# A change to a kernel

A Trainium2 kernel in Tile for eight cores. Each change is traced through the code before it is run; then its result is given, and at the end why.

## The inputs

From the reference program:

~~~python
D_MODEL = 2048
BATCH = 1
SEQ = 512
DEPTH = 1
EPS = 1e-6
HEAD_DIM = 128
GLA_HEADS = 4
GLA_DK = 64
GLA_DV = 128
GLA_GATE_RANK = 16
GLA_TAU = 16.0
GLA_CHUNK = 64
DIL_HEADS = 12
DIL_PATTERNS = ((128, 1), (512, 4), (2048, 16))
ROPE_THETA = 500000.0
ROPE_DIM = HEAD_DIM // 4
MASK_VALUE = -1e30
PEER_HEADS = 8
PEER_NKEYS = 128
PEER_NEXPERTS = PEER_NKEYS * PEER_NKEYS
PEER_QDIM = 256
PEER_TOPK = 16
PEER_TOKEN_BLOCK = 128
GLA_QK_W = GLA_HEADS * GLA_DK
GLA_V_W = GLA_HEADS * GLA_DV
DIL_W = DIL_HEADS * HEAD_DIM
MIX_W = GLA_V_W + DIL_W
IN_SPLITS = (GLA_QK_W, GLA_QK_W, GLA_V_W, GLA_GATE_RANK, GLA_GATE_RANK, GLA_V_W, DIL_W, DIL_W, DIL_W)
IN_W = sum(IN_SPLITS)
kernel_name = 'hybrid_gla_dilated_peer_encoder'
_drawn_inputs = setup_float32
def setup_float32(seed: int = 0) -> dict:
    key = jax.random.key(0)
    ks = jax.random.split(key, 16)
    f32 = jnp.float32
    def nrm(k, shape, scale):
        return jax.random.normal(k, shape, f32) * scale
    def gain(k, shape):
        return 1.0 + 0.02 * jax.random.normal(k, shape, f32)
    L = DEPTH
    return {
        'x': nrm(ks[0], (BATCH, SEQ, D_MODEL), 1.0),
        'norm1_g': gain(ks[1], (L, D_MODEL)),
        'w_in': nrm(ks[2], (L, D_MODEL, IN_W), D_MODEL ** -0.5),
        'gla_up_f': nrm(ks[3], (L, GLA_GATE_RANK, GLA_QK_W), GLA_GATE_RANK ** -0.5),
        'gla_bias_f': nrm(ks[4], (L, GLA_QK_W), 0.1),
        'gla_up_b': nrm(ks[5], (L, GLA_GATE_RANK, GLA_QK_W), GLA_GATE_RANK ** -0.5),
        'gla_bias_b': nrm(ks[6], (L, GLA_QK_W), 0.1),
        'gla_out_g': gain(ks[7], (L, GLA_V_W)),
        'q_norm_g': gain(ks[8], (L, HEAD_DIM)),
        'k_norm_g': gain(ks[9], (L, HEAD_DIM)),
        'w_out': nrm(ks[10], (L, MIX_W, D_MODEL), MIX_W ** -0.5),
        'norm2_g': gain(ks[11], (L, D_MODEL)),
        'peer_w_query': nrm(ks[12], (L, D_MODEL, PEER_HEADS * PEER_QDIM), D_MODEL ** -0.5),
        'peer_sub_keys': nrm(ks[13], (L, PEER_HEADS, 2, PEER_NKEYS, PEER_QDIM // 2), (PEER_QDIM // 2) ** -0.5),
        'peer_down': nrm(ks[14], (L, PEER_NEXPERTS, D_MODEL), D_MODEL ** -0.5),
        'peer_up': nrm(ks[15], (L, PEER_NEXPERTS, D_MODEL), PEER_HEADS ** -0.5),
    }
def setup_float32(seed=0):
    import zlib
    import numpy as np
    out = dict(_drawn_inputs(seed))
    spreads = {}
    factors = {'gla_bias_f': 3.024,
     'gla_bias_b': 2.943,
     'gla_out_g': 12.24,
     'q_norm_g': 6.661,
     'k_norm_g': 5.796,
     'norm2_g': 10.897}
    for name, (base, spread) in spreads.items():
        noise = np.random.default_rng([zlib.crc32(name.encode()), seed]).standard_normal(out[name].shape)
        drawn = base * np.exp(spread * noise) if base else spread * noise
        out[name] = jnp.asarray(drawn.astype(out[name].dtype))
    for name, factor in factors.items():
        out[name] = (out[name] * factor).astype(out[name].dtype)
    return out
def setup_inputs():
    return {k: jnp.asarray(v).astype(jnp.bfloat16) for k, v in setup_float32(0).items()}
~~~

## The kernel

This version passes the check below. Parts that the changes do not touch are left out, as marked.

~~~python
import numpy as np
from concourse import mybir
import concourse.bass as bass
BF, F16, F32 = mybir.dt.bfloat16, mybir.dt.float16, mybir.dt.float32
U16, I32 = mybir.dt.uint16, mybir.dt.int32
AL = mybir.AluOpType
AF = mybir.ActivationFunctionType
AX = mybir.AxisListType
EPS = 1e-6
DBG = []
def input_shard_spec():
    e = ("core_a", "core_b", "hbm")
# ... lines 13 to 18 left out
def _consts():
# ... lines 20 to 24 left out
    same = (a[:, None] // 64) == (a[None, :] // 64)
# ... lines 26 to 42 left out
    perm = np.zeros((128, 8, 128))
    for S_ in range(8):
        for a_ in range(16):
            perm[a_:128:32, S_, 16 * S_ + a_] = 1
    return perm.reshape(128, 1024).astype(np.float16), c16, np.ascontiguousarray(cs).astype(np.float32), T.astype(np.float32), gla, masks
def kernel(tc, ins, outs):
    nc = tc.nc
    V, S, G, PE = nc.vector, nc.scalar, nc.gpsimd, nc.tensor
    x = ins["x"][0]
    w_in = ins["w_in"][0]
    out = outs[0][0]
# ... lines 54 to 63 stand in the diff
    P = tc.sbuf_pool(name="P", bufs=1)
    PS = tc.psum_pool(name="ps", bufs=8)
    with P as p, PS as ps:
        def bank(shape=(128, 512), dt=F32, name="bk"):
            return ps.tile(list(shape), dt, name=name, tag="b")
        cons = p.tile([128, 512], F16, name="cons")
        id16, iota16, band16, dg16 = cons[:, 0:128], cons[:, 128:256], cons[:, 256:496], cons[:, 496:512]
        ident = p.tile([128, 128], F32, name="ident")
        cs = p.tile([128, 128], F32, name="cs")
        idb = p.tile([128, 128], BF, name="idb")
        mhalf = p.tile([128, 32], F32, name="mhalf")
        V.memset(mhalf[:], -0.5)
        rows = p.tile([16, 128], BF, name="rows")
        rows2 = p.tile([8, 128], BF, name="rows2")
        gcols = p.tile([128, 32], F32, name="gcols")
        rs1 = p.tile([128, 4], F32, name="rs1")
        mixT = [p.tile([128, 2, 256], F16, name=f"mixT{i}") for i in range(2)]
        wo = p.tile([128, 16, 256], BF, name="wo", tag="wo")
        wB = p.tile([128, 16, 288], BF, name="wB", tag="wB")
        wq = p.tile([128, 16, 256], BF, name="wq", tag="wq")
        xc = p.tile([128, 4, 256], BF, name="xc", tag="xc")
        keys = p.tile([128, 2, 128], BF, name="keys")
        keysT = p.tile([128, 2, 128], F16, name="keysT")
        wt = [p.tile([128, 16, 512], BF, name=f"dT{i}", tag="wt", bufs=4) for i in range(3)]
        rt = p.tile([128, 4, 2048], BF, name="rt", tag="wt", bufs=4)
        V_MULT = AL.mult
        with tc.sbuf_pool(name="E", bufs=1) as e:
            xhT = e.tile([128, 16, 512], BF, name="xhT")
            wA = e.tile([128, 16, 512], BF, name="wA")
            xtb = e.tile([128, 4, 2048], BF, name="xtb")
# ... lines 94 to 101 left out
            def wload(dst, c0, n):
                nc.sync.dma_start(out=dst, in_=w_in[:, bass.ds(c0, n)].rearrange("(k p) c -> p k c", p=128))
            isd = ((pid >> 1) | (pid >> 2)) & 1
# ... lines 105 to 107 left out
            ub = e.tile([128, 2, 2, 64], BF, name="ub")
            gq = e.tile([128, 2, 32], BF, name="gq")
            V.memset(ub[:], 0.0)
            for kq in range(4):
                for c0, off, n in ((0, pid * 128 + isd * (pid * 128 + 1056), 128), (128, pid * 128 + 256 + isd * (pid * 128 + 2336), 128), (256, pid * 0 + 1024, 32)):
                    nc.sync.dma_start(out=wB[:, 4 * kq:4 * kq + 4, c0:c0 + n], in_=w_in[512 * kq:512 * kq + 512, bass.ds(off, n)].rearrange("(k p) c -> p k c", p=128))
            for kq in range(4):
                for c0, off in ((0, pid * 256 + 512 + isd * 672), (128, pid * 256 + 640 + isd * 2080)):
                    nc.sync.dma_start(out=wA[:, 4 * kq:4 * kq + 4, c0:c0 + 128], in_=w_in[512 * kq:512 * kq + 512, bass.ds(off, 128)].rearrange("(k p) c -> p k c", p=128))
# ... lines 117 to 119 left out
            wload(wA[:, :, 256:512], pid * 256 + 1056 + isd * 3072, 256)
            for i, n in enumerate(("f", "b")):
                nc.sync.dma_start(out=ub[16 * i:16 * i + 16, :, i, :], in_=ins["gla_up_" + n][0][:, bass.ds((pid & 1) * 128, 128)].rearrange("r (h c) -> r h c", h=2))
                nc.sync.dma_start(out=ub[32:33, :, i, :], in_=ins["gla_bias_" + n][0:1, bass.ds((pid & 1) * 128, 128)].rearrange("r (h c) -> r h c", h=2))
# ... lines 124 to 126 left out
            nc.sync.dma_start(out=rows2[4:6, :], in_=ins["gla_out_g"][0:1, bass.ds((pid & 1) * 256, 256)].rearrange("o (k p) -> (o k) p", p=128))
# ... lines 128 to 130 left out
            dn, up = ins["peer_down"][0], ins["peer_up"][0]
            for i in range(3):
                nc.sync.dma_start_transpose(wt[i][:, :, :], dn[bass.ds(pid * 2048 + i * 512, 512), :])
            nc.sync.dma_start(out=wo[:], in_=ins["w_out"][0].rearrange("(k p) c -> p k c", p=128))
            nc.sync.dma_start(out=xc[:], in_=x[:, bass.ds(pid * 256, 256)].rearrange("(n p) c -> p n c", p=128))
            nc.sync.dma_start(out=wq[:], in_=ins["peer_w_query"][0].rearrange("(k p) c -> p k c", p=128))
# ... lines 137 to 143 stand in the diff
            w16B, w16A = wB[:].bitcast(F16), wA[:].bitcast(F16)
            def start():
                V.tensor_copy(out=ident[:], in_=id16)
                V.tensor_copy(out=idb[:], in_=id16)
                gb = bank([128, 32], BF, name="gb")
                PE.transpose(gb[:, 0:16], rows[0:16, :], idb[0:16, 0:16])
                V.tensor_copy(out=gcols[:, 0:16], in_=gb[:, 0:16])
                for tt in range(4):
                    for hf in range(2):
                        tb = bank([128, 8, 128], BF, name="tb")
                        for k in range(8):
                            PE.transpose(tb[:, k, :], xt[tt][:, (8 * hf + k) * 128:(8 * hf + k + 1) * 128], idb[:])
                        (S.copy if hf else V.tensor_copy)(out=xhT[:, 8 * hf:8 * hf + 8, tt * 128:(tt + 1) * 128], in_=tb[:])
                for k in range(16):
                    (G if k % 4 == 3 else V).tensor_scalar(out=w16B[:, k, :], in0=wB[:, k, :], scalar1=gcols[:, k:k + 1], scalar2=None, op0=AL.mult)
                for tt in range(4):
                    S.activation(out=xn[tt % 2], in_=xt[tt], func=AF.Square, accum_out=ss[:, tt:tt + 1])
                for k in range(16):
                    V.tensor_scalar(out=w16A[:, k, 0:256], in0=wA[:, k, 0:256], scalar1=gcols[:, k:k + 1], scalar2=None, op0=AL.mult)
                    if k == 7:
                        V.tensor_scalar(out=m1[:], in0=ss[:, 0:4], scalar1=1.0 / 2048, scalar2=EPS, op0=AL.mult, op1=AL.add)
                        G.tensor_tensor(out=rs1[:], in0=m1[:], in1=mhalf[:, 0:4], op=AL.pow)
# ... lines 166 to 175 left out
            def proj(w, n0, n1):
                acc = [bank(name="acc") for _ in range(4)]
                def step(k):
                    for tt in range(4):
                        PE.matmul(acc[tt][:, 0:n1 - n0], lhsT=xhT[:, k, tt * 128:(tt + 1) * 128], rhs=w[:, k, n0:n1], start=(k == 0), stop=(k == 15))
                def row(tt):
                    for k in range(16):
                        PE.matmul(acc[tt][:, 0:n1 - n0], lhsT=xhT[:, k, tt * 128:(tt + 1) * 128], rhs=w[:, k, n0:n1], start=(k == 0), stop=(k == 15))
                return acc, step, row
            with tc.manual_schedule():
                start()
                first, step, _ = proj(w16B, 0, 288)
                for k in range(16):
                    step(k)
            with tc.If(pid > 1) as cmp:
                with tc.manual_schedule():
                    dil(tc, nc, bank, first, xhT, w16A, w16B, rs, gain, id16, cs, T, gq, gcols, rows2, idb, mixT, mhalf)
            with cmp.Else():
                with tc.manual_schedule():
                    gla(tc, nc, bank, first, xtb, xnb, xhT, w16A, w16B, rs, gain, id16, ident, gc, mk, ub, gcols, rows2, idb, mixT, mhalf)
        with tc.sbuf_pool(name="L", bufs=1) as l:
            ms = tc.manual_schedule()
            ms.__enter__()
            mxA = p.tile([128, 8, 512], F16, name="mxA", tag="wB")
            for i in range(3):
                G.tensor_copy(out=mxA[:, i, 0:4], in_=wt[i][:, 15, 508:512])
# ... lines 202 to 208 stand in the diff
            V.tensor_scalar(out=s1[:], in0=rs1[:], scalar1=1.0, scalar2=None, op0=AL.min)
            V.tensor_tensor(out=s2[:], in0=s1[:], in1=s1[:], op=AL.mult)
            V.tensor_scalar(out=s2[:], in0=s2[:], scalar1=EPS, scalar2=None, op0=AL.mult)
            z = l.tile([128, 4, 256], F16, name="z", tag="z")
# ... lines 213 to 215 left out
            dT3 = [l.tile([128, 16, 256], BF, name=f"dT3{i}", tag=f"gA{i}") for i in range(2)]
            fbs = {}
            def turn(q):
                for hf in range(2):
                    fbs[hf] = bank([128, 8, 128], BF, name="fl")
                    for k in range(8):
                        PE.transpose(fbs[hf][:, k, :], rt[:, q, (8 * hf + k) * 128:(8 * hf + k + 1) * 128], idb[:])
            def flip(q):
                for hf in range(2):
                    fbk = bank([128, 8, 128], BF, name="fl")
                    for k in range(8):
                        PE.transpose(fbk[:, k, :], rt[:, q, (8 * hf + k) * 128:(8 * hf + k + 1) * 128], idb[:])
                    (S.copy if hf else V.tensor_copy)(out=dT3[q // 2][:, 8 * hf:8 * hf + 8, q % 2 * 128:q % 2 * 128 + 128], in_=fbk[:])
            pbs, yT = {}, {}
            ya = l.tile([128, 2, 8, 516], F16, name="ya", tag="ya")
            def wout(tt, k0, k1):
                if k0 == 0:
                    pbs[tt] = bank(name="pb")
                for k in range(k0, k1):
                    c0 = k % 2 * 256 + tt % 2 * 128
                    PE.matmul(pbs[tt][:, 0:256], lhsT=mx[tt // 2][:, k // 2, c0:c0 + 128], rhs=wo[:, k, :], start=(k == 0), stop=(k == 15))
            def xz(tt):
                V.tensor_tensor(out=x1[:, tt, :], in0=pbs[tt][:, 0:256], in1=xc[:, tt, :], op=AL.add)
                V.tensor_scalar(out=z[:, tt, :], in0=x1[:, tt, :], scalar1=s1[:, tt:tt + 1], scalar2=None, op0=AL.mult)
                S.activation(out=zj[:, tt, :], in_=x1[:, tt, :], func=AF.Square, scale=s1[:, tt:tt + 1], accum_out=sq[:, tt:tt + 1])
            def yt(tt):
                if tt % 2 == 0:
                    yT[tt // 2] = bank([128, 2, 256], F16, name="yT")
                for m in range(2):
                    PE.transpose(yT[tt // 2][:, m, tt % 2 * 128:tt % 2 * 128 + 128], z[:, tt, m * 128:(m + 1) * 128], id16)
# ... lines 246 to 251 left out
            def ygather(s):
                allx(ya[:, s], ymine[:, s], AG, "repeat")
            rho = l.tile([128, 4], F32, name="rho")
            sqa = l.tile([128, 2, 8, 2], F32, name="sqa")
            def norm2(s):
                r2 = rho[:, 2 * s:2 * s + 2]
                V.tensor_tensor(out=sqa[:, s], in0=ya[:, s, :, 512:514], in1=ya[:, s, :, 514:516], op=AL.add)
                V.tensor_reduce(out=r2, in_=sqa[:, s].rearrange("p r t -> p t r"), axis=AX.X, op=AL.add)
                V.scalar_tensor_tensor(out=r2, in0=r2, scalar=1.0 / 8, in1=s2[:, 2 * s:2 * s + 2], op0=AL.mult, op1=AL.add)
                G.tensor_tensor(out=r2, in0=r2, in1=mhalf[:, 0:2], op=AL.pow)
            upt = {}
            wu = idb[:].unsqueeze(1).to_broadcast([128, 4, 128])
            def warm(n):
# ... lines 265 to 284 stand in the diff
            wout(0, 0, 16)
            xz(0)
            wout(1, 0, 16)
            xz(1)
# ... lines 289 to 296 left out
            yt(2)
            wout(3, 8, 16)
            xz(3)
            yt(3)
# ... lines 301 to 306 stand in the diff
            sc = scc[:, 0:1024].rearrange("p (t m k) -> p t m k", t=4, m=2)
            cand = scc[:, 1024:2048].rearrange("p (t k) -> p t k", t=4)
            rhob = l.tile([128, 512], F16, name="rhob", tag="z2")
            yn = l.tile([128, 16, 512], F16, name="yn", tag="mx")
            yn4 = yn[:].rearrange("p (r m) t -> p r m t", m=2)
            def query(s):
                qbs = [bank([128, 256], name="qb") for _ in range(2)]
                for k in range(16):
                    for m in range(2):
                        PE.matmul(qbs[m][:], lhsT=wq[:, k, m * 128:(m + 1) * 128], rhs=ya[:, s, k // 2, k % 2 * 256:k % 2 * 256 + 256], start=(k == 0), stop=(k == 15))
                    if k == (8 if s else 15):
# ... lines 318 to 320 left out
                        S.copy(out=rhob[:, s * 256:(s + 1) * 256], in_=rb[:])
                for m in range(2):
                    S.copy(out=qT[:, m, s * 256:(s + 1) * 256], in_=qbs[m][:])
            def scores(s):
                for m in range(2):
                    sb = bank([128, 2, 128], name="sb")
                    for j in range(2):
                        tt = 2 * s + j
                        PE.matmul(sb[:, j, :], lhsT=qT[:, m, tt * 128:(tt + 1) * 128], rhs=keysT[:, m, :], start=True, stop=True)
                    S.copy(out=sc[:, 2 * s:2 * s + 2, m, :], in_=sb[:])
            def ynorm(s, r0=0, r1=8):
                for r in range(r0, r1):
                    (G if s == 1 and r in (2, 5) else V).tensor_tensor(
                        out=yn4[:, r, :, s * 256:(s + 1) * 256], in0=ya[:, s, r, 0:512].rearrange("p (m t) -> p m t", m=2),
# ... lines 335 to 342 stand in the diff
            ynorm(0, 4, 8)
            query(1)
            ynorm(1)
            turn(3)
            scores(1)
            for hf in range(2):
                S.copy(out=dT3[1][:, 8 * hf:8 * hf + 8, 128:256], in_=fbs[hf][:])
            upload(3)
            act = [l.tile([128, 384], F16, name=f"act{i}") for i in range(16)]
            dbk = {}
            def down(n, k0=0, k1=16):
                i = (n + 12) % 16
                if k0 == 0:
                    dbk[n] = bank(name="db")
                w = wt[i // 4][:, :, i % 4 * 128:i % 4 * 128 + 128] if i < 12 else dT3[i % 4 // 2][:, :, i % 2 * 128:i % 2 * 128 + 128]
                for k in range(k0, k1):
                    PE.matmul(dbk[n][:, 0:384], lhsT=w[:, k, :], rhs=yn[:, k, 0:384], start=(k == 0), stop=(k == 15))
                if k1 == 16:
                    S.activation(out=act[i][:], in_=dbk[n][:, 0:384], func=AF.Gelu_apprx_tanh)
# ... lines 362 to 365 left out
            gd = l.tile([128, 4, 16], F32, name="gd")
            gs = l.tile([128, 4], F32, name="gs")
            ij = l.tile([128, 2, 4, 16], U16, name="ij")
            ijf = l.tile([128, 2, 4, 16], F16, name="ijf")
# ... lines 370 to 379 stand in the diff
            perm = p.tile([128, 8, 128], F16, name="perm", tag="xc")
            nc.sync.dma_start(out=perm[:], in_=nc.inline_tensor(cp, name="c_p")[:, :].rearrange("p (a b) -> p a b", a=8))
            def top16(vals, idx, src):
                return [lambda: V.max(out=vals[:, 0:8], in_=src),
                        lambda: V.max_index(out=idx[:, 0:8], in_max=vals[:, 0:8], in_values=src),
                        lambda: V.match_replace(out=src, in_to_replace=vals[:, 0:8], in_values=src, imm_value=-1e30),
                        lambda: V.max(out=vals[:, 8:16], in_=src),
                        lambda: V.max_index(out=idx[:, 8:16], in_max=vals[:, 8:16], in_values=src)]
# ... lines 388 to 391 left out
            def topk1(tts):
                together([top16(v16[:, tt, m, :], i16[:, tt, m, :], sc[:, tt, m, :]) for tt in tts for m in range(2)])
            def topk2(tts):
                for tt in tts:
                    V.tensor_tensor(out=cand[:, tt, :].rearrange("p (a b) -> p a b", b=16),
                                    in0=v16[:, tt, 0, :].unsqueeze(2).to_broadcast([128, 16, 16]),
                                    in1=v16[:, tt, 1, :].unsqueeze(1).to_broadcast([128, 16, 16]), op=AL.add)
                together([top16(bs[:, tt, :], bp[:, tt, :], cand[:, tt, :]) for tt in tts])
            def decode(t0, t1):
                n = t1 - t0
                ts = slice(t0, t1)
                V.tensor_tensor(out=gd[:, ts], in0=bs[:, ts], in1=bs[:, ts, 0:1].to_broadcast([128, n, 16]), op=AL.subtract)
                V.tensor_tensor(out=gd[:, ts], in0=gd[:, ts], in1=rho[:, ts].unsqueeze(2).to_broadcast([128, n, 16]), op=AL.mult)
                S.activation(out=gd[:, ts], in_=gd[:, ts], func=AF.Exp)
                V.tensor_scalar(out=ij[:, 0, ts], in0=bp[:, ts], scalar1=4, scalar2=None, op0=AL.logical_shift_right)
                V.tensor_scalar(out=ij[:, 1, ts], in0=bp[:, ts], scalar1=15, scalar2=None, op0=AL.bitwise_and)
                V.tensor_copy(out=ijf[:, :, ts], in_=ij[:, :, ts])
                V.tensor_copy(out=i16f[:, ts], in_=i16[:, ts])
                for m in range(2):
                    oh = l.tile([128, 64, 16], F16, name="oh", tag="z", bufs=1)
                    ov = oh[:, 0:n * 16, :]
                    V.tensor_tensor(out=ov, in0=ijf[:, m, ts].rearrange("p t k -> p (t k)").unsqueeze(2).to_broadcast([128, n * 16, 16]),
                                    in1=iota16[:, 0:16].unsqueeze(1).to_broadcast([128, n * 16, 16]), op=AL.is_equal)
                    for t in range(n):
                        V.tensor_tensor(out=oh[:, t * 16:(t + 1) * 16, :], in0=oh[:, t * 16:(t + 1) * 16, :],
                                        in1=i16f[:, t0 + t, m, :].unsqueeze(1).to_broadcast([128, 16, 16]), op=AL.mult)
                    V.tensor_reduce(out=sel[:, ts].rearrange("p t k -> p (t k)"), in_=ov, axis=AX.X, op=AL.add)
                    V.tensor_copy(out=pay[:, ts, 32 * m:32 * m + 16], in_=sel[:, ts])
                V.tensor_reduce(out=gs[:, ts], in_=gd[:, ts], axis=AX.X, op=AL.add)
                V.reciprocal(out=gs[:, ts], in_=gs[:, ts])
                V.tensor_tensor(out=pay[:, ts, 64:80], in0=gd[:, ts], in1=gs[:, ts].unsqueeze(2).to_broadcast([128, n, 16]), op=AL.mult)
            iota8 = l.tile([128, 128, 8], F16, name="iota8", tag="z2")
            G.tensor_copy(out=iota8[:], in_=iota16.unsqueeze(2).to_broadcast([128, 128, 8]))
            topk1([3])
            topk2([3])
            decode(3, 4)
            yrep = l.tile([128, 8, 2, 8, 16], F16, name="yrep", tag="gr")
            for m in range(2):
                G.tensor_copy(out=yrep[:, :, m], in_=yn4[:, :, m, bass.ds(pid * 16 + 384, 16)].unsqueeze(2).to_broadcast([128, 8, 8, 16]))
            for i in range(3):
                down(i)
            down(3, 0, 4)
            pT = bank([128, 128], F16, name="pT3")
            PE.transpose(pT[0:96, :], pay[:, 3, :], id16)
            V.tensor_copy(out=pm3[0:96], in_=pT[0:96, :].rearrange("p (s a) -> p s a", a=16))
            pr3 = l.tile([128, 8, 16], F16, name="pr3")
            allx(pr3[:], pm3[:], AA, "rearrange")
            gpy = l.tile([128, 8192], F16, name="gpy", tag="ya")
            ybig = gpy[:, 6144:8192]
            for c in range(4):
                yp = bank([128, 4, 128], name="yp")
                for k in range(4):
                    kk = 4 * c + k
                    PE.matmul(yp[:, k, :], lhsT=yrep[:, kk // 2, kk % 2].rearrange("p r a -> p (r a)"), rhs=id16, start=True, stop=True)
                S.copy(out=ybig[:, c * 512:(c + 1) * 512], in_=yp[:].rearrange("p a b -> p (a b)"))
            topk1([0])
            down(3, 4, 16)
            px = bank([128, 96], name="px")
            PE.matmul(px[:], lhsT=pr3[0:96].rearrange("p r a -> p (r a)"), rhs=id16[0:96, 0:96], start=True, stop=True)
# ... lines 451 to 453 left out
            V.scalar_tensor_tensor(out=idx[:], in0=gat[:, 0:16], scalar=128.0, in1=gat[:, 32:48], op0=AL.mult, op1=AL.add)
            pre = l.tile([128, 16], F32, name="pre")
            gel = l.tile([128, 16], F32, name="gel")
            gD, ugs = {}, {}
            def fetch(j):
                gh = l.tile([128, 2, 2048], BF, name="gh", tag=("gB0", "gB1", "gA0", "gA1")[j % 4])
                for n in range(2):
                    a = 2 * j + n
                    gD[a] = gh[:, n, :]
                    G.indirect_dma_start(gD[a], None, dn, bass.IndirectOffsetOnAxis(ap=idx[:, a:a + 1], axis=0))
# ... lines 464 to 470 stand in the diff
                    S.activation(out=pv, in_=pv, func=AF.Copy, accum_out=pre[:, a:a + 1])
            def gate(g):
                gs4 = slice(4 * g, 4 * g + 4)
                S.activation(out=gel[:, gs4], in_=pre[:, gs4], func=AF.Gelu_apprx_tanh)
                V.tensor_tensor(out=gel[:, gs4], in0=gel[:, gs4], in1=gat[:, 64 + 4 * g:68 + 4 * g], op=AL.mult)
                V.tensor_tensor(out=cmx[:, gs4, 0:16], in0=dg16.unsqueeze(1).to_broadcast([128, 4, 16]), in1=gel[:, gs4].unsqueeze(2).to_broadcast([128, 4, 16]), op=AL.mult)
            upair = {}
            def rows_up(lo, hi):
                for n in range(lo, hi):
                    c = n % 7
                    if c < 6:
                        if c % 2 == 0:
                            upair[c // 2] = p.tile([128, 2, 2048], BF, name="ug", tag=("wo", "wq", "wB")[c // 2])
                        ugs[n] = upair[c // 2][:, c % 2, :]
# ... lines 485 to 519 stand in the diff
                o2 = [l.tile([128, 128, 8], F16, name="oh2", tag=((("ym", "z") if q % 2 else ("oi", "oj"))[n])) for n in range(2)]
                for n in (1, 0):
                    V.tensor_tensor(out=o2[n][:], in0=iota8[:], in1=ijg[:, n, q * 8:q * 8 + 8].unsqueeze(1).to_broadcast([128, 128, 8]), op=AL.is_equal)
                V.tensor_tensor(out=o2[0][:], in0=o2[0][:], in1=ijg[:, 2, q * 8:q * 8 + 8].unsqueeze(1).to_broadcast([128, 128, 8]), op=AL.mult)
                for hf in range(2):
# ... lines 525 to 529 left out
                    S.copy(out=gm[:, q // 2, :, :, a0:a0 + 4].rearrange("p s i a -> p a (s i)"), in_=gk[:])
            def gx(t):
                allx(gr[:, t], gm[:, t].rearrange("p s i a -> p s (i a)"), AA, "rearrange")
            def cmul(tt, lo=0, hi=16):
                grv = gr[:, tt].rearrange("p r (i a) -> p i r a", a=16)
                for n in range(lo, hi):
# ... lines 536 to 588 stand in the diff
                    for q in range(4):
                        PE.matmul(gbk[c][32 * q:32 * q + 32, :], lhsT=cmx[:, 4 * g + q, :], rhs=ugs[4 * g + q][:, c * 512:(c + 1) * 512], start=(g == 0), stop=(g == 3))
            ub = [bank(name="ub") for _ in range(4)]
            def mm0(n, c):
                i = (n + 12) % 16
                PE.matmul(ub[c][:], lhsT=act[i][:, 0:128], rhs=upt[i // 4][:, i % 4, c * 512:(c + 1) * 512], start=(n == 0), stop=(n == 15))
            for i in range(12):
                for c in range(4):
                    mm0(i, c)
                if i == 3:
                    gup(0)
                    rows_up(7, 11)
                    fetch(6)
                    fetch(7)
                if i == 6:
                    cmul(1)
# ... lines 605 to 618 stand in the diff
            total(12, 16)
            for c in range(4):
# ... lines 621 to 662 stand in the diff
    with tc.sbuf_pool(name="D", bufs=1) as d:
        tab = d.tile([128, 2, 4, 4, 16], F32, name="tab")
        csv = cs.rearrange("p (t c) -> p t c", c=32)
        for q in range(2):
            for n, (go, co) in enumerate(((0, 0), (16, 16), (16, 0), (0, 16))):
                G.tensor_tensor(out=tab[:, q, n], in0=csv[:, :, co:co + 16], in1=gq[:, q, go:go + 16].unsqueeze(1).to_broadcast([128, 4, 16]), op=AL.mult)
# ... lines 669 to 673 left out
        pT = [d.tile([128, 4, 512], F16, name=f"pT{h}") for h in range(2)]
        mxx = d.tile([128, 8, 4], F32, name="mxx")
        acc, tbs, pps = {}, {}, {}
        def row(n, w, c0, tt):
            if tt % 2 == 0:
                acc[n, tt // 2] = bank([128, 2, 256], name="acc")
            for k in range(16):
                PE.matmul(acc[n, tt // 2][:, tt % 2, :], lhsT=xhT[:, k, tt * 128:(tt + 1) * 128], rhs=w[:, k, c0:c0 + 256], start=(k == 0), stop=(k == 15))
        def parts(h, pr):
            if h == 0:
                return [(j, j + 1, accs[2 * pr + j][:, 0:256].unsqueeze(1)) for j in range(2)]
            return [(0, 2, acc[h, pr][:])]
        def norm(h, pr):
            sqj = d.tile([128, 4, 128], F32, name="sqj", tag="sqj", bufs=2)
            sq2 = sqj[:].rearrange("p (t b) e -> p t (b e)", t=2)
            for j0, j1, a in parts(h, pr):
                S.activation(out=sq2[:, j0:j1], in_=a, func=AF.Square)
            sv = ss[:, h, pr, :]
            V.tensor_reduce(out=sv, in_=sqj[:], axis=AX.X, op=AL.add)
            V.scalar_tensor_tensor(out=sv.rearrange("p (t q) -> p t q", t=2), in0=sv.rearrange("p (t q) -> p t q", t=2), scalar=1.0 / 128, in1=rs[:, 4 + 2 * pr:6 + 2 * pr].unsqueeze(2).to_broadcast([128, 2, 2]), op0=AL.mult, op1=AL.add)
            G.tensor_tensor(out=sv, in0=sv, in1=mhalf[:, 0:4], op=AL.pow)
        def rope(h, pr):
            sv = ss[:, h, pr, :]
            qv = qn[h][:, 2 * pr:2 * pr + 2]
            for j0, j1, a in parts(h, pr):
                n = 2 * (j1 - j0)
                V.tensor_tensor(out=qv[:, j0:j1].rearrange("p t q e -> p (t q) e"), in0=a.rearrange("p t (q e) -> p (t q) e", e=128), in1=sv[:, 2 * j0:2 * j1].unsqueeze(2).to_broadcast([128, n, 128]), op=AL.mult)
            x1, x2 = qv[:, :, :, 0:16], qv[:, :, :, 16:32]
            tv = [tab[:, :, n, 2 * pr:2 * pr + 2].rearrange("p q t c -> p t q c") for n in range(4)]
            r = [d.tile([128, 2, 2, 16], F32, name=f"r{n}", tag=f"r{n}", bufs=2) for n in range(4)]
            for n, src in enumerate((x1, x2, x2, x1)):
                V.tensor_tensor(out=r[n][:], in0=src, in1=tv[n], op=AL.mult)
            V.tensor_tensor(out=x1, in0=r[0][:], in1=r[1][:], op=AL.subtract)
            V.tensor_tensor(out=x2, in0=r[2][:], in1=r[3][:], op=AL.add)
        def flipqk(h, pr):
            if pr == 0:
                tbs[h] = accs[h][:].bitcast(F16).rearrange("p (q t) -> p q t", q=2)
            for tt in (2 * pr, 2 * pr + 1):
                for q in range(2):
                    PE.transpose(tbs[h][:, q, tt * 128:(tt + 1) * 128], qn[h][:, tt, q, :], id16)
# ... lines 714 to 737 left out
        def pv(h):
# ... lines 739 to 758 left out
        V.tensor_copy(out=gcols[:, 16:22], in_=gb2[:, 0:6])
        V.tensor_scalar(out=gp[:, 0:1], in0=gcols[:, 18:19], scalar1=128 ** -0.5, scalar2=None, op0=AL.mult)
        V.tensor_copy(out=gp[:, 1:2], in_=gcols[:, 19:20])
# ... lines 762 to 805 left out
def gla(tc, nc, bank, acc, xtb, xnb, xhT, wA, wB, rs, gain, id16, ident, gc, mk, ub, gcols, rows2, idb, mixT, mhalf):
    V, S, G, PE = nc.vector, nc.scalar, nc.gpsimd, nc.tensor
    with tc.sbuf_pool(name="Gl", bufs=1) as d:
# ... lines 809 to 824 left out
        for tt in range(4):
            V.tensor_scalar(out=gd[:, tt, :], in0=acc[tt][:, 256:288], scalar1=rs[:, tt:tt + 1], scalar2=None, op0=AL.mult)
        for tt in range(4):
# ... lines 828 to 841 left out
        for tt in range(4):
            PE.transpose(gt[0:32, tt * 128:(tt + 1) * 128], gd[:, tt, :], id16)
        V.tensor_copy(out=gdT[0:32, :], in_=gt[0:32, :])
# ... lines 845 to 857 left out
        S.activation(out=ab[:], in_=ab[:], func=AF.Exp, scale=-1.0)
        S.activation(out=ab[:], in_=ab[:], func=AF.Ln, bias=1.0)
# ... lines 860 to 897 left out
        def gate(tt):
            rb = bk[1, tt // 2][:, tt % 2, :]
            V.scalar_tensor_tensor(out=sr[:, tt, :], in0=th[:, tt, :], scalar=1.0, in1=rb, op0=AL.add, op1=AL.mult)
# ... lines 901 to 904 left out
        V.tensor_copy(out=gcols[:, 16:22], in_=gb2[:, 0:6])
        V.tensor_scalar(out=og[:], in0=gcols[:, 20:22], scalar1=0.5, scalar2=None, op0=AL.mult)
# ... lines 907 to 911 left out
        def flip(tt):
            tb = bank([128, 4, 128], F32, name="tbq")
            for h in range(2):
                PE.transpose(tb[:, h, :], qi[:, tt, h].rearrange("p d c -> p (d c)"), ident[:])
                PE.transpose(tb[:, 2 + h, :], ki[:, tt, h].rearrange("p d c -> p (d c)"), ident[:])
            V.tensor_copy(out=qT[:, :, tt * 128:(tt + 1) * 128], in_=tb[:, 0:2, :])
            S.copy(out=kT[:, :, tt * 128:(tt + 1) * 128], in_=tb[:, 2:4, :])
            S.copy(out=q16[:, :, tt * 128:(tt + 1) * 128], in_=tb[:, 0:2, :])
# ... lines 920 to 938 left out
        S.activation(out=dec[:], in_=dcb[:], func=AF.Exp)
# ... lines 940 to 964 left out
        on = d.tile([128, 4, 2, 128], F16, name="on")
# ... lines 966 to 991 left out
        def send(pr):
            tb = bank([128, 2, 256], F16, name="tbo")
            for h in range(2):
                for j in range(2):
                    PE.transpose(tb[:, h, j * 128:(j + 1) * 128], on[:, 2 * pr + j, h, :], id16)
            for h in range(2):
                if pr:
                    V.tensor_scalar(out=mixT[1][:, h, :], in0=tb[:, h, :], scalar1=og[:, h:h + 1], scalar2=None, op0=AL.mult)
                else:
                    S.activation(out=mixT[0][:, h, :], in_=tb[:, h, :], func=AF.Copy, scale=og[:, h:h + 1])
# ... lines 1002 to 1018 left out
~~~

## The check

Each version is built for the chip and then run in the instruction-level simulator with its race detector on. The run must end, and the outputs must be finite and agree with the reference within bounds. A version can fail by a data race, a semaphore race, a deadlock, NaN or inf, wrong values, a read of memory that it has not written, or a refusal by the build. The simulator fills memory that was never written with NaN and refuses most reads of bytes that still belong to an earlier tile. Tile gives a tile its slot at its first write; tiles of one tag take their slots in the order in which the code first writes them, while other ready work may be reordered; a deadlock over slots is found when the kernel is built.

## Change 1, to the kernel above

~~~diff
--- before.py
+++ after.py
@@ -54,10 +54,12 @@
     pid = nc.partition_id()
     groups = [list(range(8))]
     cp, c16, ccs, cT, cg, cm = _consts()
-    def allx(dst, src, pat, kind):
+    def allx(dst, src, pat, kind, then=None):
         with tc.collective(replica_groups=groups, shared_outs=[dst], sems=1) as cc:
             (r,) = cc.sems
             inc = cc.remote_dma_broadcast_einops(dst, src, remote_sem=r, **{kind: pat})
+            if then is not None:
+                then()
             cc.wait_inc(r, inc, acquire=[dst])
     AG = "R p f -> S p R f"
     AA = "R p S f -> S p R f"
@@ -137,7 +139,6 @@
             nc.sync.dma_start(out=keys[:], in_=ins["peer_sub_keys"][0, 0].rearrange("c k d -> k c d"))
             def rload(q):
                 nc.sync.dma_start(out=rt[:, q, :], in_=dn[bass.ds(pid * 2048 + 1536 + q * 128, 128), :])
-            rload(0)
             ss = e.tile([128, 8], F32, name="ss")
             m1 = e.tile([128, 4], F32, name="m1")
             rs = e.tile([128, 16], F32, name="rs")
@@ -202,7 +203,7 @@
             mxB = l.tile([128, 8, 512], F16, name="mxB", tag="mx")
             mx = [mxA, mxB]
             for s in range(2):
-                allx(mx[s][:], mixT[s][:].rearrange("p h t -> p (h t)"), AG, "repeat")
+                allx(mx[s][:], mixT[s][:].rearrange("p h t -> p (h t)"), AG, "repeat", None if s else lambda: G.dma_start(out=rt[:, 0, :], in_=dn[bass.ds(pid * 2048 + 1536, 128), :]))
             x1 = l.tile([128, 4, 256], F32, name="x1")
             s1 = l.tile([128, 4], F32, name="s1")
             s2 = l.tile([128, 4], F32, name="s2")
@@ -265,20 +266,19 @@
                 sb = bank(name="wm")
                 for _ in range(n):
                     PE.matmul(sb[:], lhsT=idb[:], rhs=wu, start=True, stop=True)
-            def upload(i, after=None):
+            def upload(i, after=None, eng=V):
                 u = p.tile([128, 4, 2048], BF, name=f"up{i}", tag="wt", bufs=4)
                 upt[i] = u
                 if after is not None:
-                    V.tensor_copy(out=u[:, :, 0:1], in_=after)
+                    eng.tensor_copy(out=u[:, :, 0:1], in_=after)
                 for q in range(4):
                     e0 = i * 512 + q * 128
                     nc.sync.dma_start(out=u[:, q, :], in_=up[bass.ds(pid * 2048 + e0, 128), :])
-            flip(0)
             kt = bank([128, 2, 128], BF, name="kt")
             for c in range(2):
                 PE.transpose(kt[:, c, :], keys[:, c, :], idb[:])
             V.tensor_copy(out=keysT[:], in_=kt[:])
-            warm(6)
+            warm(9)
             G.tensor_copy(out=rt[:, 1:3, 0:1], in_=mxB[:, 0:2, 0:1])
             rload(1)
             rload(2)
@@ -301,6 +301,7 @@
             ysend(1)
             norm2(0)
             ygather(1)
+            flip(0)
             flip(1)
             qT = l.tile([128, 2, 512], F16, name="qT", tag="z")
             scc = p.tile([128, 2048], F32, name="scc", tag="wB")
@@ -335,8 +336,8 @@
                         in1=rhob[:, s * 256:(s + 1) * 256].unsqueeze(1).to_broadcast([128, 2, 256]), op=AL.mult)
             query(0)
             ynorm(0, 0, 4)
+            scores(0)
             flip(2)
-            scores(0)
             norm2(1)
             V.tensor_copy(out=rt[:, 3, 0:1], in_=ya[:, 1, 0, 0:1])
             rload(3)
@@ -370,10 +371,12 @@
             i16f = l.tile([128, 4, 2, 16], F16, name="i16f")
             sel = l.tile([128, 4, 16], F32, name="sel")
             pay = l.tile([128, 4, 96], F16, name="pay")
-            pm = l.tile([128, 8, 48], F16, name="pm")
+            pms = [l.tile([128, 8, n], F16, name=f"pm{n}") for n in (16, 32)]
+            prs = [l.tile([128, 8, n], F16, name=f"pr{n}") for n in (16, 32)]
             pm3 = l.tile([128, 8, 16], F16, name="pm3")
             G.memset(pay[:], 0.0)
-            G.memset(pm[:], 0.0)
+            G.memset(pms[0][:], 0.0)
+            G.memset(pms[1][:], 0.0)
             G.memset(pm3[:], 0.0)
             cmx = l.tile([128, 16, 32], F16, name="cmx")
             G.memset(cmx[:], 0.0)
@@ -464,7 +467,7 @@
             def dots(lo, hi):
                 for a in range(lo, hi):
                     pv = gD[a].bitcast(F16)
-                    (G if a < 2 else V).tensor_tensor(out=pv, in0=gD[a], in1=ybig, op=AL.mult)
+                    V.tensor_tensor(out=pv, in0=gD[a], in1=ybig, op=AL.mult)
             def total(lo, hi):
                 for a in range(lo, hi):
                     pv = gD[a].bitcast(F16)
@@ -485,35 +488,22 @@
                     else:
                         ugs[n] = gpy[:, 4096:6144].bitcast(BF)
                     G.indirect_dma_start(ugs[n], None, up, bass.IndirectOffsetOnAxis(ap=idx[:, n:n + 1], axis=0))
-            for j in range(4):
-                fetch(j)
-            rows_up(0, 2)
-            dots(0, 2)
-            topk1([1, 2])
-            topk2([0, 1, 2])
-            decode(0, 3)
-            for i in range(4, 12):
-                down(i)
-                if i == 7:
-                    upload(0)
-            pT = bank([128, 384], F16, name="pT")
-            for tt in range(3):
-                PE.transpose(pT[0:96, tt * 128:(tt + 1) * 128], pay[:, tt, :], id16)
-            V.tensor_copy(out=pm[0:96].rearrange("p s (t a) -> p t s a", a=16), in_=pT[0:96, :].rearrange("p (t s a) -> p t s a", s=8, a=16))
-            pr = l.tile([128, 8, 48], F16, name="pr")
-            allx(pr[:], pm[:], AA, "rearrange")
-            rows_up(2, 4)
-            total(0, 2)
-            dots(2, 4)
-            down(12)
-            total(2, 4)
-            xb = [bank([128, 48], F32, name="xb") for _ in range(3)]
-            for q in range(3):
-                for r in range(8):
-                    PE.matmul(xb[q][:], lhsT=band16[32 * q:32 * q + 16, 112 - 16 * r:240 - 16 * r], rhs=pr[32 * q:32 * q + 16, r, :], start=(r == 0), stop=(r == 7))
             ijg = l.tile([128, 3, 48], F16, name="ijg")
-            for q in range(3):
-                V.tensor_copy(out=ijg[:, q, :], in_=xb[q][:])
+            def ptr(g):
+                t0, t1 = ((0, 1), (1, 3))[g]
+                pT = bank([128, 128 * (t1 - t0)], F16, name="pT")
+                for tt in range(t0, t1):
+                    PE.transpose(pT[0:96, (tt - t0) * 128:(tt - t0 + 1) * 128], pay[:, tt, :], id16)
+                V.tensor_copy(out=pms[g][0:96].rearrange("p s (t a) -> p t s a", a=16), in_=pT[0:96, :].rearrange("p (t s a) -> p t s a", s=8, a=16))
+                allx(prs[g][:], pms[g][:], AA, "rearrange")
+            def spread(g):
+                c0, c1 = ((0, 16), (16, 48))[g]
+                xb = [bank([128, c1 - c0], F32, name="xb") for _ in range(3)]
+                for q in range(3):
+                    for r in range(8):
+                        PE.matmul(xb[q][:], lhsT=band16[32 * q:32 * q + 16, 112 - 16 * r:240 - 16 * r], rhs=prs[g][32 * q:32 * q + 16, r, :], start=(r == 0), stop=(r == 7))
+                for q in range(3):
+                    V.tensor_copy(out=ijg[:, q, c0:c1], in_=xb[q][:])
             gm = gpy[:, 0:6144].rearrange("p (t s i a) -> p t s i a", t=3, s=8, i=16)
             gr = l.tile([128, 3, 8, 256], F16, name="gr", tag="gr")
             def gtok(q):
@@ -536,53 +526,71 @@
                     i = (n + 12) % 16
                     av = act[i][:, tt * 128:(tt + 1) * 128].rearrange("p (r a) -> p r a", a=16)
                     V.tensor_tensor(out=av, in0=av, in1=grv[:, i], op=AL.mult)
-            upload(1, pr[:, 0:4, 0:1])
-            down(13)
-            fetch(4)
+            fetch(0)
+            fetch(1)
+            topk2([0])
+            decode(0, 1)
+            down(4)
+            down(5)
+            ptr(0)
+            fetch(2)
+            fetch(3)
+            topk1([1, 2])
+            down(6)
+            spread(0)
+            down(7)
             gtok(0)
-            down(14)
+            down(8)
             gtok(1)
             gx(0)
-            fetch(5)
+            upload(0, gr[:, 0, 0:4, 0:1], G)
+            topk2([1, 2])
+            decode(1, 3)
+            down(9)
+            down(10)
+            ptr(1)
+            rows_up(0, 4)
+            dots(0, 2)
+            down(11)
+            total(0, 2)
+            cmul(0, 0, 12)
+            fetch(4)
+            down(12)
+            spread(1)
+            upload(1, prs[1][:, 0:4, 0:1])
+            down(13)
             gtok(2)
+            down(14)
             gtok(3)
             gx(1)
-            rows_up(4, 6)
             down(15)
             gtok(4)
             gtok(5)
             gx(2)
-            rows_up(6, 7)
+            rows_up(4, 7)
             upload(2)
-            gate(0)
-            cmul(0)
+            dots(2, 4)
+            total(2, 4)
+            cmul(0, 12, 16)
+            fetch(5)
             dots(4, 8)
             total(4, 8)
-            po2 = gpy[:, 0:4096].rearrange("p (n f) -> p n f", n=2)
+            gate(0)
+            po4 = gpy[:, 0:4096].rearrange("p (s n f) -> p n s f", s=8, n=2)
             xch = l.tile([128, 4, 8, 256], F16, name="xch", tag="mx")
-            pq2 = xch[:, 0:2]
-            oa2 = xch[:, 2:4].bitcast(BF)
-            def finish(tt, n):
+            pq = xch[:, 0:2].rearrange("p a r f -> p (a r f)")
+            oa = xch[:, 2:4].rearrange("p a r f -> p (a r f)").bitcast(BF)
+            pq4 = pq.rearrange("p (r n f) -> p n r f", r=8, n=2)
+            oa4 = oa.rearrange("p (r n f) -> p n r f", r=8, n=2)
+            def fold(tt, n, om):
                 fb = bank(name="fb")
                 for r in range(8):
-                    PE.matmul(fb[:, 0:256], lhsT=(perm[:, r, :] if tt == 3 else id16), rhs=pq2[:, n % 2, r, :], start=(r == 0), stop=(r == 7))
-                om = l.tile([128, 256], BF, name="om", tag="om", bufs=2)
-                V.tensor_tensor(out=om[:], in0=fb[:, 0:256], in1=x1[:, tt, :], op=AL.add)
-                oa = oa2[:, n % 2]
-                allx(oa, om[:], AG, "repeat")
-                nc.sync.dma_start(out=out[tt * 128:(tt + 1) * 128, :], in_=oa.rearrange("p r f -> p (r f)"))
-            halves = ((0, 1024), (1024, 2048))
-            ph = [pq2[:, 1].rearrange("p r f -> p (r f)")[:, a:b].rearrange("p (r f) -> p r f", r=8) for a, b in halves]
-            def tail(h):
-                n0, n1 = 128 * h, 128 * h + 128
-                fb = bank(name="fb")
-                for r in range(8):
-                    PE.matmul(fb[:, 0:128], lhsT=id16, rhs=ph[h][:, r, :], start=(r == 0), stop=(r == 7))
-                om = l.tile([128, 256], BF, name="om", tag="om", bufs=2)
-                V.tensor_tensor(out=om[:, 0:128], in0=fb[:, 0:128], in1=x1[:, 2, n0:n1], op=AL.add)
-                allx(oa2[:, 1][:, :, n0:n1], om[:, 0:128], AG, "repeat")
-            def send(n):
-                allx(pq2[:, n % 2], po2[:, n % 2].rearrange("p (s f) -> p s f", s=8), AA, "rearrange")
+                    PE.matmul(fb[:, 0:256], lhsT=(perm[:, r, :] if tt == 3 else id16), rhs=pq4[:, n, r, :], start=(r == 0), stop=(r == 7))
+                V.tensor_tensor(out=om, in0=fb[:, 0:256], in1=x1[:, tt, :], op=AL.add)
+            def omt():
+                return l.tile([128, 2, 256], BF, name="om", tag="om")
+            def store(tt, src):
+                nc.sync.dma_start(out=out[tt * 128:(tt + 1) * 128, :].rearrange("p (r f) -> p r f", r=8), in_=src)
             gbk = [bank(name="gb") for _ in range(4)]
             def gup(g):
                 for c in range(4):
@@ -605,14 +613,14 @@
                     gate(1)
                     dots(8, 12)
                     total(8, 12)
-            gup(1)
-            rows_up(11, 13)
             for c in range(4):
                 for i in range(12, 16):
                     mm0(i, c)
-                V.tensor_copy(out=po2[:, 0, c * 512:(c + 1) * 512], in_=ub[c][:])
-            send(0)
-            rows_up(13, 15)
+                V.tensor_copy(out=po4[:, 0, 2 * c:2 * c + 2, :], in_=ub[c][:].rearrange("p (s f) -> p s f", s=2))
+                if c == 1:
+                    gup(1)
+                    rows_up(11, 14)
+            allx(pq4[:, 0], po4[:, 0], AA, "rearrange")
             dots(12, 14)
             gate(2)
             dots(14, 16)
@@ -621,42 +629,57 @@
                 ub = bank(name="ub")
                 for i in range(16):
                     PE.matmul(ub[:], lhsT=act[i][:, 128:256], rhs=upt[i // 4][:, i % 4, c * 512:(c + 1) * 512], start=(i == 0), stop=(i == 15))
-                V.tensor_copy(out=po2[:, 1, c * 512:(c + 1) * 512], in_=ub[:])
+                V.tensor_copy(out=po4[:, 1, 2 * c:2 * c + 2, :], in_=ub[:].rearrange("p (s f) -> p s f", s=2))
                 if c == 0:
                     gup(2)
-                    rows_up(15, 16)
+                    rows_up(14, 16)
                     cmul(2)
                 if c == 1:
-                    finish(0, 0)
                     gate(3)
-                if c == 2:
-                    gup(3)
-                    for cc in range(4):
-                        (S.copy if cc % 2 else V.tensor_copy)(out=po2[:, 0, cc * 512:(cc + 1) * 512], in_=gbk[cc][:])
-                    send(2)
-            send(1)
-            def last(c, ub):
+            om0 = omt()
+            fold(0, 0, om0[:, 0, :])
+            allx(oa4[:, 0], om0[:, 0, :], AG, "repeat")
+            store(0, oa4[:, 0])
+            phb = l.tile([128, 2, 8, 128], F16, name="phb", tag="gB1")
+            fin = l.tile([128, 8, 256], BF, name="fin", tag="gB0")
+            hp = gpy[:, 6144:8192].rearrange("p (h c) -> p h c", h=2)
+            hv = [hp[:, h].rearrange("p (s c f) -> p c s f", s=8, c=2) for h in range(2)]
+            def last(c):
+                ub = bank(name="ub")
                 for i in range(16):
                     PE.matmul(ub[:], lhsT=act[i][:, 256:384], rhs=upt[i // 4][:, i % 4, :].rearrange("p (s c f) -> p c s f", s=8, c=4)[:, c], start=(i == 0), stop=(i == 15))
-            hv = [po2[:, 1, a:b].rearrange("p (s c f) -> p c s f", s=8, c=2) for a, b in halves]
-            hs = [po2[:, 1, a:b].rearrange("p (s f) -> p s f", s=8) for a, b in halves]
-            for c in range(4):
-                ub = bank(name="ub")
-                last(c, ub)
                 ubv = ub[:].rearrange("p (s f) -> p s f", s=8)
                 V.tensor_copy(out=hv[c // 2][:, c % 2, 0:4], in_=ubv[:, 0:4])
                 S.copy(out=hv[c // 2][:, c % 2, 4:8], in_=ubv[:, 4:8])
-                if c == 0:
-                    finish(3, 2)
-                if c == 1:
-                    finish(1, 1)
-                    allx(ph[0], hs[0], AA, "rearrange")
-                if c == 2:
-                    tail(0)
-            allx(ph[1], hs[1], AA, "rearrange")
-            warm(5)
-            tail(1)
-            nc.sync.dma_start(out=out[256:384, :], in_=oa2[:, 1].rearrange("p r f -> p (r f)"))
+            def hsend(h):
+                allx(phb[:, h], hp[:, h].rearrange("p (s f) -> p s f", s=8), AA, "rearrange")
+            def hfold(h, om):
+                fb = bank(name="fb")
+                for r in range(8):
+                    PE.matmul(fb[:, 0:128], lhsT=id16, rhs=phb[:, h, r, :], start=(r == 0), stop=(r == 7))
+                V.tensor_tensor(out=om, in0=fb[:, 0:128], in1=x1[:, 2, h * 128:(h + 1) * 128], op=AL.add)
+            last(0)
+            gup(3)
+            for cc in range(4):
+                (S.copy if cc % 2 else V.tensor_copy)(out=po4[:, 0, 2 * cc:2 * cc + 2, :], in_=gbk[cc][:].rearrange("p (s f) -> p s f", s=2))
+            allx(pq.rearrange("p (r f) -> p r f", r=8), gpy[:, 0:4096].rearrange("p (s f) -> p s f", s=8), AA, "rearrange")
+            last(1)
+            hsend(0)
+            last(2)
+            om1 = omt()
+            fold(3, 0, om1[:, 0, :])
+            fold(1, 1, om1[:, 1, :])
+            allx(oa.rearrange("p (r f) -> p r f", r=8), om1[:].rearrange("p n f -> p (n f)"), AG, "repeat")
+            store(3, oa4[:, 0])
+            store(1, oa4[:, 1])
+            last(3)
+            hsend(1)
+            om2 = omt()
+            hfold(0, om2[:, 0, 0:128])
+            warm(4)
+            hfold(1, om2[:, 0, 128:256])
+            allx(fin[:], om2[:, 0, :], AG, "repeat")
+            store(2, fin[:])
             ms.__exit__(None, None, None)
 def dil(tc, nc, bank, accs, xhT, wA, wB, rs, gain, id16, cs, T, gq, gcols, rows2, idb, mixT, mhalf):
     V, S, G, PE = nc.vector, nc.scalar, nc.gpsimd, nc.tensor
~~~

### Trace

1. Hunks in order.
   - `allx` gains `then`, run between the broadcast and `wait_inc`.
   - `rload(0)` goes. The first `mx` exchange issues `G.dma_start` into `rt[:, 0, :]` instead.
   - `upload` gains `eng`. `flip(0)` moves behind `ygather(1)`, and `warm(6)` becomes `warm(9)`.
   - `scores(0)` moves ahead of `flip(2)`.
   - `pm`/`pr` split into `pms`/`prs` of 16 and 32 columns.
   - `dots` runs on V only.
   - The middle schedule is rewritten with `ptr`, `spread` and split `cmul`.
   - `po2`/`pq2`/`oa2` become `po4`/`pq4`/`oa4`. `om` becomes one [128, 2, 256] tile.
   - The tail is rewritten: `phb` on `gB1`, `fin` on `gB0`, `hp` in `gpy[:, 6144:8192]`.

2. Is `rt[:, 0]` written before it is read? The lambda names rows `pid * 2048 + 1536`, length 128, which is `rload(0)`'s range. Its only reader is `flip(0)`, now much later. The copy is plain, which the Trainium skill allows from GpSimd. Tag `wt` has 4 slots: three hold `dT0..2`, and the fourth is free for `rt` at this first write. For `s == 1` the argument is `None`, so the lambda runs once.

3. Can the new DMA upset the collective? It signals its own completion, while `wait_inc` counts `r`, which only the remote writes raise. It sits after the send, so no peer waits for it. `G.tensor_copy(out=mxA[:, i, 0:4], in_=wt[i][:, 15, 508:512])` still holds the exchange behind the three DMA transposes. Their meeting with the remote writes that the core itself sends, which the hang page of the Trainium skill warns of, stays excluded. How the builder treats an instruction inside that block is not printed.

4. `flip(0)` writes `dT3[0][:, :, 0:128]`, first read by `down(0)`. `scores(0)` needs `qT` columns 0:256 from `query(0)` and `keysT`; both precede it.

5. Slots of `wt`. `upload(3)` follows `turn(3)`, the last reader of `rt`. With `i = (n + 12) % 16`, `down(4..7)` read `dT0`, `down(8..11)` read `dT1`, and `down(12..15)` read `dT2`. `upload(0)` comes after `down(8)`, `upload(1)` after `down(12)`, and `upload(2)` after `down(15)`. Each finds its slot's readers already issued. `gr[:, 0, 0:4, 0:1]` is [128, 4, 1], like `u[:, :, 0:1]`. It is SBUF to SBUF on G, written by `gx(0)` just before, and legal.

6. `ptr(0)`: `pT` is [128, 128] F16. It transposes `pay[:, 0, :]`, filled by `decode(0, 1)`, and `pms[0]` splits with t = 1. `ptr(1)`: 256 columns, `tt` 1 and 2, t = 2. Partitions 96:128 are sent too, and the two memsets fill them. `spread(0)` fills `ijg[:, q, 0:16]`; `spread(1)` fills 16:48. `gtok(0)` and `gtok(1)` read columns 0:8 and 8:16, `gtok(2..5)` read 16:48. Each is covered. The three row groups write three separate `xb` banks, so row tiles never share a bank.

7. Does `decode(1, 3)` collide with `gtok(1)` over tag `z`? Both use a 2048-byte tile. `gtok(1)`'s matmuls precede the decode in a manual schedule and the next `z` user is `gtok(3)`, after it. No slot is asked for while a later-written reader holds it.

8. Expert rows.
   - `fetch(2)` and `fetch(3)` take `gA0`/`gA1` after `down(0..3)`.
   - `fetch(4)` takes `gB0` after `total(0, 2)`, and `fetch(5)` takes `gB1` after `total(2, 4)`.
   - `fetch(6)` and `fetch(7)` follow `total(4, 8)`.
   - `rows_up(0, 4)` uses `wo` and `wq`.
   - `rows_up(4, 7)` takes `wB` after the last `scc` use in `topk2([1, 2])`. Row 6 lands in `gpy[:, 4096:6144]` after `gx(2)`.
   - `rows_up(7, 11)` follows `gup(0)`.
   - `rows_up(11, 14)` follows `gup(1)`: 11 and 12 need rows 4 and 5 read, and 13 needs row 6 read. All are.
   - `rows_up(14, 16)` retakes `wo`, holding rows 7 and 8, after `gup(2)`.

9. Do the products come early enough? `cmul(0, 0, 12)` touches `act[12..15]` and `act[0..7]`, made by `down(0..11)`, all issued. The remaining four follow `down(15)`. `gate(0)` follows `total(2, 4)`. `gup(1)` inside the c loop follows `gate(1)`, and `gate(3)` follows `total(12, 16)` and precedes `gup(3)`.

10. PSUM banks: `ub` 4 plus `gbk` 4 make 8 in the mm0 phase, and `gup(1)` at `c == 1` opens none. Later `gbk` holds 4 while one `ub` or `fb` is live at a time. Each `gbk` quadrant group starts once at g = 0.

11. Output layout. `po4[:, 0, 2c:2c+2, :]` takes 2 × 256 = 512 columns of `ub[c]`. `pq` and `oa` have 4096 elements each, and with r = 8, n = 2, f = 256. The combined exchange sends blocks of 512 = (n f), so `pq4[:, 0]` becomes tile 3 and `pq4[:, 1]` tile 1. `fold(3, 0)` and `fold(1, 1)` match. `perm` is used for tile 3 only.

12. Is `pq4[:, 0]` overwritten while `fold(0, 0)` reads it, perhaps on another core? `shared_outs=[dst]` makes the exchange await readiness of the destination. The fold is earlier in order, and its reads belong to the same `xch` tile. `po4[:, 0]` is rewritten by V and S only after the first send, a tracked read. The same holds for `oa4[:, 0]` against `store(0, ...)`.

13. The halves: `hp[:, h]` is 1024 = 8 × 2 × 64. `last(0)` writes c % 2 = 0, `last(1)` writes 1, and then `hsend(0)`. `last(2)` and `last(3)` feed `hsend(1)`. `hp` overlays `ybig`, last read by `dots(14, 16)`. Row 13 ends at 6144, so `gup(3)` keeps its bytes. `phb` and `fin` need 4096 bytes in 8192-byte slots, whose `gh` tiles were last read in `total(8, 12)`.

14. `om` now has one slot of 1024 bytes, previously two of 512. `om0` is sent before `om1` is written, and `om1` before `om2`. No cycle over the slot appears. `store` writes row ranges 0, 3, 1 and 2, covering all four. `fin` takes both 128-column folds. The `pms` pair costs 256 + 512 = 768 bytes, as `pm` did, and `prs` likewise replaces `pr`.

15. Removed names `pm`, `pr`, `po2`, `pq2`, `oa2`, `finish`, `tail`, `send` have no printed user left. `xch` on tag `mx` follows `yn`, whose last reader is `down(15)`.

16. No step ends in a fault. The riskiest new access is the DMA into `rt[:, 0, :]` inside the open collective. It closes on the free fourth `wt` slot, its separate completion, and `flip(0)` as a later reader of the same tile. Next is the reuse of `pq` by the combined exchange, closed by `shared_outs=[dst]`. The forecast is a pass, with some doubt left for how the builder treats the instruction within the collective.

Verdict before the run: it passes the check (chance of passing: 82 in 100).

### Result

The version passed the check.

## Why change 1 passed

A near version failed with a data race:

~~~text
concourse.bass_interp.WorkerRaceCondition: Worker process crashed during simulation: 1 (exit code 1), 3 (exit code 1), 4 (exit code 1), 5 (exit code 1), 6 (exit code 1), 7 (exit code 1), 8 (exit code 1)
[cut]
~~~

From that version to this one:

~~~diff
--- before.py
+++ after.py
@@ -499,9 +499,10 @@
             def spread(g):
                 c0, c1 = ((0, 16), (16, 48))[g]
-                xb = bank([128, 3, c1 - c0], F32, name="xb")
+                xb = [bank([128, c1 - c0], F32, name="xb") for _ in range(3)]
                 for q in range(3):
                     for r in range(8):
-                        PE.matmul(xb[:, q, :], lhsT=band16[32 * q:32 * q + 16, 112 - 16 * r:240 - 16 * r], rhs=prs[g][32 * q:32 * q + 16, r, :], start=(r == 0), stop=(r == 7))
-                V.tensor_copy(out=ijg[:, :, c0:c1], in_=xb[:])
+                        PE.matmul(xb[q][:], lhsT=band16[32 * q:32 * q + 16, 112 - 16 * r:240 - 16 * r], rhs=prs[g][32 * q:32 * q + 16, r, :], start=(r == 0), stop=(r == 7))
+                for q in range(3):
+                    V.tensor_copy(out=ijg[:, q, c0:c1], in_=xb[q][:])
             gm = gpy[:, 0:6144].rearrange("p (t s i a) -> p t s i a", t=3, s=8, i=16)
             gr = l.tile([128, 3, 8, 256], F16, name="gr", tag="gr")
~~~

The easiest place to break is `spread`. Its matmuls take `band16[32 * q:32 * q + 16, ...]` and `prs[g][32 * q:32 * q + 16, r, :]`, so q = 0, 1, 2 start at partitions 0, 32 and 64: three different row tiles of the array. The Trainium skill's PSUM page states that different row tiles may not access one PSUM bank at the same time and that software must keep them apart. Queue order on TensorE does not do that. The line that keeps it right is `xb = [bank([128, c1 - c0], F32, name="xb") for _ in range(3)]`, since each `bank` call gives a tile in a bank of its own. The eight matmuls of one q share a row tile and accumulate in order.

The near version wrote `xb[:, q, :]` of one `bank([128, 3, c1 - c0])`. Disjoint columns do not help, because the rule goes by bank and quadrant, and these outputs share both. Its run ended in `WorkerRaceCondition` in several workers. The message names no pair, so the likely pair is two matmuls of neighbouring q. The lines that differ are only these.

Elsewhere, `fold(0, 0)` reads `pq4[:, 0]` before the combined exchange refills it. That exchange declares its destination in `shared_outs=[dst]`, and the run found no race there.

On a chip. No chip run of this version is shown, and a pass in the simulator leaves that open.

The trace in hindsight. Step 6 decided it: "The three row groups write three separate `xb` banks" is exactly what separates this version from the near one. It gave the fact one sentence and did not rank it in step 16, which named the DMA inside the open collective as the riskiest access. The near run shows that the bank split was the sharper edge. The result settles, for the simulator, step 3's doubt about how the builder treats an instruction issued between the broadcast and `wait_inc`, and step 12's reliance on `shared_outs=[dst]` for readiness on other cores. Both steps rested on builder behaviour that is not printed.

To carry over. When matmuls whose operands start at different 32-partition rows are regrouped or their outputs merged, check that row tiles of one tiling mode still write different PSUM banks or different 32-partition quadrants, or have a wait or an explicit drain between them; disjoint columns of one bank are not enough.
